# A change to a kernel

A Trainium2 kernel in raw Bass. Each change is traced through the code before it is run; then its result is given, and at the end why.

## The inputs

From the reference program:

~~~python
D_MODEL = 1024
BATCH = 1
SEQ = 256
DEPTH = 2
HEAD_DIM = 64
MOBA_HEADS = D_MODEL // (2 * HEAD_DIM)
MOBA_BLOCK = 256
MOBA_TOPK = 3
NSA_HEADS = D_MODEL // (2 * HEAD_DIM)
NSA_KV_GROUPS = 2
NSA_HEADS_PER_GROUP = NSA_HEADS // NSA_KV_GROUPS
NSA_CMP_BLOCK = 32
NSA_CMP_STRIDE = 16
NSA_CMP_HIDDEN = 256
NSA_SLC_BLOCK = 64
NSA_TOPN = 16
NSA_WINDOW = 512
NSA_FORCE_SCORE = 1e6
FOX_HEADS = D_MODEL // HEAD_DIM
D_FF = 4 * D_MODEL
REL_BUCKETS = 32
REL_MAX_DISTANCE = 1024
QUERY_BLOCK = 128
SEQ_ALIGN = MOBA_BLOCK
RMS_EPS = 1e-5
NEG_INF = -1e30
MOBA_W = MOBA_HEADS * HEAD_DIM
NSA_W = NSA_HEADS * HEAD_DIM
NSA_KV_W = NSA_KV_GROUPS * HEAD_DIM
EVEN_SPLITS = (MOBA_W, MOBA_W, MOBA_W, NSA_W) + (NSA_KV_W,) * 6 + (3 * NSA_HEADS,)
EVEN_IN = sum(EVEN_SPLITS)
FOX_W = FOX_HEADS * HEAD_DIM
ODD_SPLITS = (FOX_W, FOX_W, FOX_W, FOX_HEADS)
ODD_IN = sum(ODD_SPLITS)
N_BIAS_HEADS = MOBA_HEADS + NSA_HEADS
DEPTH_2 = 1
D_MIX = D_MODEL
D_POOL = D_MIX // 2
Q_BLOCK = 128
def setup_inputs(seed=0):
    out = dict(first_inputs(seed))
    for name, value in second_inputs(seed + 1).items():
        if name != "x":
            out[name + "_2"] = value
    return out
def setup_inputs(seed=0):
    import zlib
    import numpy as np
    out = dict(_drawn_inputs(seed))
    spreads = {}
    factors = {'mix_norm': 5.207,
     'cmp_pos_k': 8.0,
     'final_norm': 2.842,
     'b_ada_2': 2.908,
     'g_ffn1_2': 7.293,
     'g_mix_2': 4.866,
     'pool_scale_2': 6.509,
     'g_ffn2_2': 7.564}
    for name, (base, spread) in spreads.items():
        noise = np.random.default_rng([zlib.crc32(name.encode()), seed]).standard_normal(out[name].shape)
        drawn = base * np.exp(spread * noise) if base else spread * noise
        out[name] = jnp.asarray(drawn.astype(out[name].dtype))
    for name, factor in factors.items():
        out[name] = (out[name] * factor).astype(out[name].dtype)
    return out
~~~

## The kernel

This version passes the check below. Parts that the changes do not touch are left out, as marked.

~~~python
from contextlib import ExitStack
from functools import partial
import numpy as np
import concourse.bass as bass
from concourse import mybir
F32 = mybir.dt.float32
F32R = mybir.dt.float32r
ALU = mybir.AluOpType
ACT = mybir.ActivationFunctionType
AX_X = mybir.AxisListType.X
P = 128
T = 256
TT = T // P
D = 1024
KT = D // P
HD = 64
HEADS = 8
UNIT = 2048
HALF = UNIT // 2
RING = 4
FF1 = 4096 // T
FF2 = 2816 // T
N_CMP = 15
# ... lines 24 to 33 stand in the diff
    ("out_even", 4), ("mlp0", 2 * FF1),
    ("v_fox", 4), ("qk_fox", 8), ("out_fox", 4), ("mlp1", 2 * FF1),
    ("glu0", 3 * FF2), ("uv_dil", 4), ("qk_dil", 4), ("out_dil", 4), ("glu1", 3 * FF2),
]
FIRST = {}
N_UNITS = 0
for _name, _n in PHASES:
    FIRST[_name] = N_UNITS
    N_UNITS += _n
CMP_UNITS = 4
COLS = {}
N_COLS = 0
for _name, _n in [("ident", P), ("mix0", 8), ("mlp0", 8), ("mix1", 8), ("mlp1", 8), ("gf1", 8), ("gmix", 8), ("gf2", 8),
                  ("final", 8), ("pool_scale", 4), ("pos", 32), ("row_ok", 2), ("b_ada", N_ADA), ("tri", P), ("cmp_w2", 256),
                  ("w_pool", 512), ("w_forget", 128)]:
    COLS[_name] = N_COLS
    N_COLS += _n
VW = {"even": 12 * HD, "fox": 16 * HD, "dil": 8 * HD}
BANK_A = (0, 1, 3, 6)
BANK_B = (4, 7, 2, 5)
BANK_S, BANK_PT = 6, 3
EVEN, FOX, DIL = (0, 24), (24, 40), (40, 48)
N_HEADS = DIL[1]
CMP_COL = 2 * N_HEADS
class Tick:
    def __init__(self, tag, j, u, part, parts):
        self.tag, self.j, self.u, self.part, self.parts = tag, j, u, part, parts
        self.s, self.t, self.pv, self.closed = [], [], [], []
        done = part + 1 if parts <= 2 or (tag.startswith("out") and j == 2) else (part + 1) // 2
        self.halves = 2 * (self.u + 2) + (2 if parts == 1 else done)
    def at(self, tag, j, part):
        return (self.tag, self.j, self.part) == (tag, j, part)
def plan(units, heads_at, lag_t=3.8, lag_pv=1.4):
    ticks = []
    now = 0.0
    scored, turned = [], []
    for tag, j, parts, length in units:
        for part in range(2 if tag.startswith("out") and j == 2 else parts):
            tick = Tick(tag, j, FIRST[tag] + j, part, parts)
            begin = now
            for i, where in heads_at.items():
                if where == (tag, j, part):
                    tick.s.append(i)
                    scored.append((begin, i))
                    now += 0.4
            if scored and scored[0][0] + lag_t <= begin:
                tick.t.append(scored.pop(0)[1])
                if tick.t[0] % 2:
                    turned.append((begin, tick.t[0]))
                now += 0.2
            if len(turned) >= 2 and turned[1][0] + lag_pv <= begin:
                tick.pv += [turned.pop(0)[1], turned.pop(0)[1]]
                now += 1.3
            now += length / parts
            ticks.append(tick)
    assert not scored and not turned, (scored, turned)
    assert all(any(i in tick.s for tick in ticks) for i in heads_at)
    return ticks
def close_tiles(ticks, first, tiles_before=0):
    for tick in ticks:
        tick.closed = [tiles_before + (i - first) // 2 for i in tick.pv if i >= first and i % 2 == 1]
    for tick, later, last in reversed(list(zip(ticks, ticks[1:], ticks[2:]))):
        if len(tick.closed) == 2:
            later.closed = [tick.closed.pop()] + later.closed
    return ticks
MLP_ORDER = [("A", 0), ("A", 1)] + [f for j in range(FF1 - 2) for f in (("F", j + 2), ("R", j))] + [("R", FF1 - 2), ("R", FF1 - 1)]
GLU_ORDER = ([("A", 0), ("A", 1)] + [f for j in range(FF2 - 1) for f in (("G", j + 1), ("U", j + 1), ("D", j))] + [("D", FF2 - 1)])
def spread(first, where):
    return {first + n: w for n, w in enumerate(where)}
F_LEN, R_LEN = 5.74, 5.44
EVEN_UNITS = ([("v_even", j, 2, R_LEN) for j in (2, 3)] + [("kcvc", 0, 2, F_LEN), ("kskw", 0, 2, F_LEN), ("nq0", 0, 2, F_LEN),
              ("nq1", 0, 4, F_LEN), ("qm0", 0, 4, F_LEN), ("km0", 0, 4, F_LEN), ("km1", 0, 4, F_LEN), ("qm1", 0, 4, F_LEN)]
              + [("out_even", j, 4, R_LEN) for j in range(3)])
EVEN_TICKS = plan(EVEN_UNITS, spread(EVEN[0], [
    ("nq1", 0, 1), ("nq1", 0, 2), ("nq1", 0, 3), ("qm0", 0, 0), ("qm0", 0, 1), ("qm0", 0, 2), ("qm0", 0, 3),
    ("km0", 0, 0), ("km0", 0, 1), ("km0", 0, 2), ("km0", 0, 3), ("km1", 0, 0), ("km1", 0, 1), ("km1", 0, 2),
    ("km1", 0, 3), ("qm1", 0, 0), ("qm1", 0, 1), ("qm1", 0, 2), ("qm1", 0, 3), ("out_even", 0, 0),
    ("out_even", 0, 1), ("out_even", 0, 2), ("out_even", 0, 3), ("out_even", 1, 0)]))
# ... lines 112 to 135 left out
def build(nc, stream, ada, cols, x, c_row, rel_table, rel_pick, dil_bias, pool_mat, b_forget, final_norm, g_final, out):
    ctx = ExitStack()
    with ctx:
# ... lines 139 to 193 left out
        rpick = place("rpick", [33, REL], at=soft_at)
        rrow = place("rrow", [16, REL], at=soft_at + 2048)
# ... lines 196 to 217 left out
        relt = place("relt", [33, 16])
# ... lines 219 to 235 left out
        ps = [ctx.enter_context(nc.psum_tensor(f"bank{i}", [P, 512], F32)) for i in range(8)]
        rel_dram = nc.dram_tensor("rel_scratch", (16, REL + 1), F32)
# ... lines 238 to 242 left out
        pick_landed = sem("pick_landed")
# ... lines 244 to 270 left out
        pool_step = sem("pool_step")
        masked = sem("masked")
        zeros_set = sem("zeros_set")
        rel_rows = sem("rel_rows")
        rel_rows_sb = sem("rel_rows_sb")
        rel_stored = sem("rel_stored")
# ... lines 277 to 428 left out
        MLP_BANKS = ((4, 7), (2, 5))
        GATE_BANKS, UP_BANKS = (2, 5), (4, 7)
        ADA_OF = {"mlp0": (0, 30), "mlp1": (30, 48), "glu0": (48, N_ADA)}
        def ada_pieces(name, j):
            if name not in ADA_OF:
                return range(0)
            (first, last), j0, n = ADA_OF[name], *{"mlp0": (3, FF1 - 3), "mlp1": (3, FF1 - 5), "glu0": (1, FF2 - 3)}[name]
            if j < j0:
                return range(0)
            return range(first + (last - first) * min(j - j0, n) // n, first + (last - first) * min(j - j0 + 1, n) // n)
        block = ctx.enter_context(nc.Block())
        @block.sync
        def _(sp):
            sp.dma_start(h[:, 0, :], x[0:P, :]).then_inc(x_landed[0], 16)
            sp.dma_start(h[:, 1, :], x[P:T, :]).then_inc(x_landed[1], 16)
            for u in range(N_UNITS):
                if u >= RING:
                    sp.wait_ge(unit_used, u - RING + 1)
                for part in range(2):
                    part_ = slice(HALF * part, HALF * part + HALF)
                    sp.dma_start(raw[:, u % RING, part_], stream[u][:, part_]).then_inc(raw_landed[u % RING][part], 16)
                if u == FIRST["qm0"] + 2:
                    sp.wait_ge(cmp_used, 2)
                    for half in range(2):
                        sp.dma_start(cmpw[:, half, :], stream[N_UNITS + 2 + half]).then_inc(cmp_landed[2 + half], 16)
                if u == RING - 1:
                    sp.dma_start(par[:, COLS["pool_scale"]:N_COLS], cols[:, COLS["pool_scale"]:N_COLS]).then_inc(par_landed, 16)
                if u in (RING - 1, RING + 1):
                    half = (u - RING + 1) // 2
                    sp.dma_start(cmpw[:, half, :], stream[N_UNITS + half]).then_inc(cmp_landed[half], 16)
            for t in range(TT):
                for k in range(2):
                    quarter = slice(512 + 256 * k, 768 + 256 * k)
                    sp.wait_ge(out_ready, 2 * t + k + 1)
                    sp.dma_start(out[t * P:(t + 1) * P, quarter], tok[:, t, quarter]).then_inc(out_stored, 16)
            sp.wait_ge(out_stored, 128)
        POOL_ROUNDS = {"gf1": FIRST["glu0"] + 1, "gmix": FIRST["uv_dil"] + 1, "gf2": FIRST["glu1"] + 1}
        def wait_raw(engine, u, part):
            engine.wait_ge(raw_landed[u % RING][part], 16 * (u // RING + 1))
        @block.gpsimd
        def _(pool):
            def zeros(tiles, before):
                pool.memset(k_lo2[HD:P, tiles, 0, :].bitcast(F32), 0.0).then_inc(zeros_ready, 1)
                pool.wait_ge(zeros_ready, before + 1)
                pool.memset(k_lo2[0:HD, tiles, 1, :].bitcast(F32), 0.0).then_inc(zeros_ready, 1)
                pool.wait_ge(zeros_ready, before + 2)
            def scale(first, last):
                for i in range(first, last):
                    pool.wait_ge(weight_ready, i + 1)
                    for t, lo, hi in ((1, 0, 256), (0, 256, 384)):
                        p_ = prob[:, i % 4, lo:hi]
                        gate = 1.0 if heads[i][5] is None else gates[:, t, heads[i][5]:heads[i][5] + 1]
                        ins = pool.tensor_scalar(p_, p_, wgt[:, 2 * i + t:2 * i + t + 1], gate, ALU.mult, ALU.mult)
                    ins.then_inc(probs_scaled, 1)
            def mask(c):
                pool.wait_ge(cum_landed[c], 16)
                four = slice(4 * c, 4 * c + 4)
                tri = pc_("tri", P).unsqueeze(1).to_broadcast([P, 4, P])
                pool.tensor_tensor(cum_early[:, four, :], cum_row[:, four, 0:P], tri, ALU.add).then_inc(masked, 1)
                pool.tensor_tensor(cum_row[:, four, P:T], cum_row[:, four, P:T], tri, ALU.add).then_inc(masked, 1)
            def modulation_weights(first, last):
                for p in range(first, last):
                    if p >= ADA_BUFS:
                        pool.wait_ge(ada_done, p - ADA_BUFS + 1)
                    pool.dma_start(ada_raw[:, p % ADA_BUFS, :], ada[p]).then_inc(ada_landed[p % ADA_BUFS], 16)
            def silu_input():
                pool.dma_start(silu_row[:, :], c_row.partition_broadcast(P)).then_inc(c_landed, 16)
            def round_half(name):
                u = POOL_ROUNDS[name]
                wait_raw(pool, u, 1)
                pool.wait_ge(hi_ready, 2 * u + 1)
                pool.tensor_copy(w_hi[:, u % RING, HALF:UNIT], raw[:, u % RING, HALF:UNIT]).then_inc(hi_ready, 1)
            def store_gate(j):
                pool.wait_ge(gain_ready, j + 1)
                pool.dma_start(bass.AP(gate_dram, j * D, [[KT, P], [1, KT]]), gatec[:, KT * j:KT * j + KT]).then_inc(gate_stored, 16)
            def gate_rows(j):
                pool.wait_ge(gate_stored, 16 * j + 16)
# ... lines 506 to 518 stand in the diff
            pool.dma_start(rel_band[:, HEADS:16, :], bass.AP(rel_dram, HEADS * (REL + 1), [[1, P], [REL + 1, HEADS], [1, T]])).then_inc(rel_landed[0], 16)
            pool.wait_ge(unit_used, FIRST["kskw"])
            pool.dma_start(rel_band[:, 0:HEADS, :], bass.AP(rel_dram, 0, [[1, P], [REL + 1, HEADS], [1, T]])).then_inc(rel_landed[1], 16)
            scale(*EVEN)
            pool.wait_ge(bank_turned, TURN["mlp0"] + 8)
            zeros(slice(6, 8), 2)
            pool.wait_ge(unit_used, FIRST["mlp0"] + 3)
            silu_input()
            modulation_weights(*ADA_OF["mlp0"])
            pool.wait_ge(ada_done, ADA_OF["mlp0"][1])
            pool.wait_ge(bank_turned, TURN["mix1"] + 8)
            pool.wait_ge(cum_ready, 1)
            pool.dma_start(cum_dram[:, :], cum[:, :]).then_inc(cum_stored, 16)
            pool.wait_ge(cum_stored, 16)
            pool.wait_ge(par_landed, 16)
            def forget_gates(c):
                if c > 0:
                    pool.wait_ge(unit_used, FIRST["qk_fox"] + c - 1)
                pool.dma_start(cum_row[:, 4 * c:4 * c + 4, :], bass.AP(cum_dram, 4 * c * T, [[0, P], [T, 4], [1, T]])).then_inc(cum_landed[c], 16)
            forget_gates(0)
            mask(0)
            forget_gates(1)
            mask(1)
            forget_gates(2)
            forget_gates(3)
            scale(FOX[0], FOX[0] + 2)
            mask(2)
            scale(FOX[0] + 2, FOX[0] + 6)
            mask(3)
            scale(FOX[0] + 6, FOX[1])
            pool.wait_ge(bank_turned, TURN["mlp1"] + 8)
            pool.wait_ge(unit_used, FIRST["mlp1"] + 3)
            silu_input()
            pool.dma_start(row[:, :], final_norm.partition_broadcast(P)).then_inc(row_landed, 16)
            pool.wait_ge(row_landed, 16)
            pool.tensor_tensor(gate_row[:, :], row[:, :], row[:, :], ALU.mult).then_inc(gain_squared, 1)
            modulation_weights(ADA_OF["mlp1"][0], ADA_OF["mlp1"][1] + ADA_BUFS)
            store_gate(0)
            round_half("gf1")
            pool.wait_ge(bank_turned, TURN["gf1"] + 8)
            pool.wait_ge(unit_used, FIRST["glu0"] + 3)
            gate_rows(0)
            store_gate(1)
            modulation_weights(ADA_OF["mlp1"][1] + ADA_BUFS, N_ADA)
            pool.dma_start(dil_b[:, :, :], dil_bias).then_inc(dil_landed, 16)
            pool.dma_start(poolm[:, :, :, :], pool_mat).then_inc(dil_landed, 16)
            pool.wait_ge(h_final, 4)
            pool.dma_start(row[:, :], g_final.partition_broadcast(P)).then_inc(row_landed, 16)
            round_half("gmix")
            pool.wait_ge(bank_turned, TURN["gmix"] + 8)
            gate_rows(1)
            store_gate(2)
            scale(*DIL)
            round_half("gf2")
            pool.wait_ge(bank_turned, TURN["gf2"] + 8)
            pool.wait_ge(unit_used, FIRST["glu1"] + 3)
            gate_rows(2)
        @block.scalar
        def _(act):
            steps = [0]
            def chain(ins):
                steps[0] += 1
                ins.then_inc(act_step, 1)
                act.wait_ge(act_step, steps[0])
            halves = [0]
            def left_to_pool(name):
                assert halves[0] == 2 * POOL_ROUNDS[name] + 1
                halves[0] += 1
            def round_half():
                if halves[0] < 2 * N_UNITS:
                    u, part = halves[0] // 2, halves[0] % 2
                    wait_raw(act, u, part)
                    if part == 0 and u - 1 in POOL_ROUNDS.values():
                        act.wait_ge(hi_ready, 2 * u)
                    part_ = slice(HALF * part, HALF * part + HALF)
                    nc.scalar.activation(w_hi[:, u % RING, part_], raw[:, u % RING, part_], ACT.Copy).then_inc(hi_ready, 1)
                    halves[0] += 1
            def advance(upto):
                while halves[0] < 2 * min(upto, N_UNITS):
# ... lines 598 to 622 left out
            def turned(name, t, gain, shift=None, chunks=(0, 1, 2, 3)):
                m = TURN[name] + 4 * t
                ts = slice(t * P, (t + 1) * P)
                for c in chunks:
# ... lines 627 to 645 left out
                    if shift is not None:
# ... lines 647 to 650 left out
                        ins = nc.scalar.activation(a_hi[:, 2 * c:2 * c + 2, ts], shifted[:, c, :, :], ACT.Copy)
                    ins.then_inc(act_high, 1)
            def scale(name, t):
# ... lines 654 to 656 left out
                for who, c1 in scaled_parts(name, t):
                    if who == "act":
                        nc.scalar.activation(tok[:, t, c0:c1], h[:, t, c0:c1], ACT.Copy, scale=inv).then_inc(rows_scaled_act, 1)
# ... lines 660 to 698 left out
            def stack(key):
# ... lines 700 to 706 left out
                for b in range(2):
                    src = ps[bank][HD * b:HD * b + HD, :].rearrange("p (a b) -> p a b", a=2)
                    for half in ((b, 1 - b) if keys else (b,)):
                        ins = nc.scalar.activation(two[HD * half:HD * half + HD, tile:tile + 2, b, :], src, ACT.Copy,
                                                   scale=1.0 if keys else -0.125)
                    ins.then_inc(feat_hi, 1)
            def pairs(v):
                act.wait_ge(unit_used, FIRST["kcvc"] + 1)
                for g in range(2):
                    src = ps[4][HD * g:HD * g + HD, v * T:(v + 1) * T]
                    nc.scalar.activation(pair[0:HD, v, g, :], src, ACT.Copy)
                    ins = nc.scalar.activation(pair[HD:P, v, g, 0:T - 1], src[:, 1:T], ACT.Copy)
                ins.then_inc(pairs_taken, 1)
            def values(kind, which):
                act.wait_ge(unit_used, FIRST[V_PHASE[kind]] + 4)
                for t, bank, w, c0 in [value_moves(kind)[k] for k in which]:
                    nc.scalar.activation(v_cols(kind, t, c0, w), ps[bank][:, 0:w], ACT.Copy).then_inc(values_act, 1)
            def mixer(kind, ticks, extras):
                prev = None
                for tick in ticks:
# ... lines 727 to 732 left out
                    for j in tick.t:
                        if j % 2 == 0:
# ... lines 735 to 737 left out
                            nc.scalar.activation(probT[:, j % TURNED, :], ps[BANK_PT][:, 0:SW], ACT.Copy).then_inc(probsT_act, 1)
# ... lines 739 to 748 left out
                    if prev is not None:
                        for n in prev.closed:
                            m, bank, c0 = TILES[kind][n]
                            if kind == "even" and n < 4:
                                act.wait_ge(cpv_done, n // 2 + 1)
                            else:
                                act.wait_ge(pv_done, n + dict(even=NSA - 8, fox=FOX[0], dil=DIL[0])[kind] // 2 + 1)
                            nc.scalar.activation(q_two[:, m, 0, :], ps[bank][:, c0:c0 + T], ACT.Copy).then_inc(tile_hi, 1)
                    prev = tick
            def begin(name, gated=False):
                u0 = FIRST[name]
                width = T if gated else 2 * T
                for t in range(TT):
                    if t == 0:
                        act.wait_ge(rows_done, BEGIN[name] + 1)
                    else:
                        act.wait_ge(unit_used, u0 + 2)
                    nc.scalar.activation(hid_act[:, 1 + t, 0:width], ps[BEGIN_BANKS[t]][:, 0:width],
                                         ACT.Silu if gated else ACT.Relu).then_inc(row_act, 1)
                    if t == 0:
                        for half in range(4):
                            round_half()
                for n, bank in enumerate(HIDDEN_BANKS[name]):
                    act.wait_ge(hid_turned, 2 * BEGIN[name] + 2)
                    nc.scalar.activation(hid_hi[:, n, :], ps[bank][:, :], ACT.Copy).then_inc(act_feat, 1)
            def rests(slot, banks, done, first_halves, units):
                for nt, bank in enumerate(banks):
                    if nt == 0:
                        act.wait_ge(half_done, first_halves)
                    else:
                        act.wait_ge(unit_used, units)
                    nc.scalar.activation(cross[:, slot, nt, :], ps[bank][:, T:2 * T], ACT.Copy).then_inc(done, 1)
            def mlp(name):
                u0 = FIRST[name]
                begin(name)
                for n, (kind, j) in enumerate(MLP_ORDER[:-1]):
                    if kind == "R" and j + 2 < FF1:
                        j += 2
                        x = act_feat_before[name] + j
                        act.wait_ge(hid_ready, x * 3 + 2)
                        chain(nc.scalar.activation(hid_act[:, j % 3, :], hid_act[:, j % 3, :], ACT.Relu))
                        chain(nc.scalar.activation(hid_f[:, :], hid_act[:, j % 3, :], ACT.Square))
                        nc.scalar.activation(hid_hi[:, j % 3, :], hid_f[:, :], ACT.Copy).then_inc(act_feat, 1)
                    if n >= 2:
                        advance(u0 + n + 3)
                    if kind == "F":
                        x = act_feat_before[name] + j
                        if j > 2:
                            act.wait_ge(hid_ready, (x - 1) * 3 + 2)
                        rests(0, MLP_BANKS[j % 2], crossed, HALF_BEFORE[name] + j - 1, u0 + n + 1)
                        if j == 3:
                            silu_of_c(1 if name == "mlp0" else 2)
            def glu(name):
                u0 = FIRST[name]
                begin(name, True)
                for n, (kind, j) in enumerate(GLU_ORDER[:-1]):
                    if kind == "U":
                        act.wait_ge(gate_summed, GLU_BEFORE[name] + 2 * j)
                        nc.scalar.activation(hid_act[:, j % 3, :], hid_act[:, j % 3, :], ACT.Silu).then_inc(act_feat, 1)
                    if n >= 2:
                        advance(u0 + n + 3)
                    if kind == "G":
                        if j > 1:
                            act.wait_ge(gate_summed, GLU_BEFORE[name] + 2 * (j - 1))
                        rests(0, GATE_BANKS, crossed, HALF_BEFORE[name] + 2 * j - 1, u0 + n + 1)
                    if kind == "U":
                        if j > 1:
                            act.wait_ge(up_summed, GLU_BEFORE[name] + 2 * (j - 1))
                        rests(1, UP_BANKS, up_crossed, HALF_BEFORE[name] + 2 * j, u0 + n + 1)
            def silu_of_c(n):
                act.wait_ge(c_landed, 16 * n)
                nc.scalar.activation(silu_row[:, :], silu_row[:, :], ACT.Silu).then_inc(silu_ready, 1)
            act.dma_start(par[:, 0:COLS["pool_scale"]], cols[:, 0:COLS["pool_scale"]]).then_inc(norms_landed, 16)
            act.wait_ge(dve_step, 1)
            nc.scalar.activation(stat[:, 10, :], stat[:, 9, :], ACT.Sqrt)
            gain0 = pc_("mix0", KT)
            act.wait_ge(x_landed[0], 16)
            nc.scalar.activation(tok[:, 0, 0:512], h[:, 0, 0:512], ACT.Square, scale=1.0 / 32, accum_out=stat[:, 0, 0:1]).then_inc(sumsq, 2)
            root("mix0", 0)
            square_half("mix0", 1, 0)
            square_half("mix0", 1, 1)
            root("mix0", 1)
            round_half()
            act.wait_ge(norms_landed, 16)
            turned("mix0", 0, gain0, chunks=(0,))
            round_half()
            turned("mix0", 1, gain0, chunks=(0,))
            turned("mix0", 0, gain0, chunks=(1,))
            round_half()
            turned("mix0", 1, gain0, chunks=(1,))
            round_half()
            for t in range(TT):
                turned("mix0", t, gain0, chunks=(2,))
            round_half()
            round_half()
            for t in range(TT):
                turned("mix0", t, gain0, chunks=(3,))
# ... lines 846 to 852 stand in the diff
                    act.wait_ge(unit_used, FIRST["v_even"] + 4)
                    for t in range(TT):
                        ins = nc.scalar.activation(gates_e[:, t, :], ps[BANK_A[2 * t + 1]][:, 256:280], ACT.Exp, scale=-1.0)
                    ins.then_inc(gates_exp, 1)
                    values("even", (1,))
                if tick.at("kcvc", 0, 1):
                    values("even", (3,))
                for v, where in enumerate((("nq1", 0, 2), ("qm0", 0, 3))):
                    if tick.at(*where):
                        act.wait_ge(cmp_used, 2 * v + 2)
                        nc.scalar.activation(hid4[:, v, :], ps[(2, 7)[v]][:, 0:256], ACT.Copy).then_inc(hidden_rows, 1)
                for v, where in enumerate((("qm0", 0, 1), ("km0", 0, 2))):
                    if tick.at(*where):
                        act.wait_ge(hidden_turned, v + 1)
                        nc.scalar.activation(hidc_e[:, v, :, 0:30], ps[(2, 7)[v]][:, 0:64].rearrange("p (h n) -> p h n", h=2)[:, :, 0:30],
                                             ACT.Exp, scale=-1.0).then_inc(hidden_exp, 1)
                if tick.at("qm0", 0, 3):
                    act.wait_ge(ck_done, 1)
                    nc.scalar.activation(kc[:, :, 0, 0:15], ps[2][:, 0:32].rearrange("p (g n) -> p g n", g=2)[:, :, 0:15],
                                         ACT.Copy).then_inc(kc_hi, 1)
                if tick.at("km0", 0, 0):
                    act.wait_ge(crows, 1)
                    nc.scalar.activation(score_rows[:, :, :], ps[2][:, :].rearrange("p (g t) -> p g t", g=2), ACT.Copy).then_inc(crows_sb, 1)
                if tick.at("km1", 0, 0):
                    act.wait_ge(cshifted, 1)
                    nc.scalar.activation(pc[:, :, 0:15], pc[:, :, 0:15], ACT.Exp, scale=-1.0).then_inc(cprobs, 1)
                if tick.at("km1", 0, 3):
                    act.wait_ge(cv_done, 1)
                    nc.scalar.activation(vcmp[0:15, :, :], ps[7][0:15, 256:384], ACT.Copy).then_inc(vcmp_ready, 1)
                for c, where in enumerate(CT_AT):
                    if tick.at(*where):
                        act.wait_ge(cprobsT, c + 1)
                        nc.scalar.activation(pcT[c][0:15, :, :], ps[(2, 7, 2, 7)[c]][0:15, :].rearrange("p (a b) -> p a b", a=2),
                                             ACT.Copy).then_inc(cprobsT_sb, 1)
            mixer("even", EVEN_TICKS, even_extras)
            norm_turn("mlp0", pc_("mlp0", KT))
            mlp("mlp0")
            norm_turn("mix1", pc_("mix1", KT))
            advance(FIRST["v_fox"] + 4)
            def fox_extras(tick):
                if tick.at("v_fox", 2, 1):
                    act.wait_ge(fz_taken, 1)
                    chain(nc.scalar.activation(fz[:, 2, :], fz[:, 1, :], ACT.Exp))
                    nc.scalar.activation(fz[:, 3, :], fz[:, 2, :], ACT.Ln, bias=1.0).then_inc(fz_exp, 1)
                    nc.scalar.activation(stat[:, 10, :], stat[:, 9, :], ACT.Exp)
                if tick.at("qk_fox", 0, 0):
                    values("fox", (1,))
                if tick.at("qk_fox", 0, 1):
                    values("fox", (3,))
            mixer("fox", FOX_TICKS, fox_extras)
            norm_turn("mlp1", pc_("mlp1", KT))
            mlp("mlp1")
            act.wait_ge(gain_ready, 2)
            fused_turn("gf1", gainc[:, 0:KT], modc[:, 0:KT])
            glu("glu0")
            gated_turn("gmix", gainc[:, KT:2 * KT], modc[:, 3 * KT:4 * KT])
            advance(FIRST["uv_dil"] + 4)
            def dil_extras(tick):
                if tick.at("uv_dil", 2, 1):
                    nc.scalar.activation(stat[:, 10, :], stat[:, 9, :], ACT.Exp)
                if tick.at("qk_dil", 0, 0):
                    act.wait_ge(unit_used, FIRST["uv_dil"] + 4)
                    for t in range(TT):
                        nc.scalar.activation(u_rows[:, t, :], ps[BANK_A[2 * t]][:, :], ACT.Copy).then_inc(u_taken, 1)
                if tick.at("qk_dil", 0, 1):
                    for c in range(2):
                        act.wait_ge(pooled_done, c + 1)
                        nc.scalar.activation(pooledT[:, 2 * c:2 * c + 2, :], ps[(7, 2)[c]][:, :].rearrange("p (g t) -> p g t", g=2),
                                             ACT.Copy).then_inc(pooled_taken, 1)
                if tick.at("qk_dil", 1, 1):
                    act.wait_ge(par_landed, 16)
                    for c in range(2):
                        act.wait_ge(y_done, c + 1)
                        for k in range(2):
                            m = 2 * c + k
                            ins = nc.scalar.activation(q_two[:, 4 + m, 0, :], ps[(7, 2)[c]][:, k * T:(k + 1) * T],
                                                       ACT.Identity, scale=pc_("pool_scale", 1, m))
# ... lines 930 to 934 left out
            for t in range(TT):
# ... lines 936 to 938 left out
                for k in range(2):
                    quarter = slice(256 * k, 256 * k + 256)
                    nc.scalar.activation(tok[:, t, quarter], ada_raw[:, t, quarter], ACT.Copy, scale=stat[:, 7, t:t + 1]).then_inc(out_ready_act, 1)
# ... lines 942 to 1423 left out
        def _(pe):
# ... lines 1425 to 1572 left out
                else:
                    units = 17 + 2 * ((i - DIL[0]) // 4)
                return 2 * units - 1 + heads[i][2]
            def scores(kind, i, first):
                qt_, kt_, b = heads[i][:3]
                if i == first:
                    pe.wait_ge(values_act, VALUES[kind][0])
                    pe.wait_ge(values_dve, VALUES[kind][1])
                    if kind == "even":
                        pe.wait_ge(gates_exp, 1)
                pe.wait_ge(feat_taken, stacked(i))
                if i >= 1:
                    pe.wait_ge(logits_ready, i)
                bank = ps[BANK_S]
                for t, lo, w in ((1, 0, 256), (0, 256, 128)):
                    qs = q_two[:, qt_, b, t * P:(t + 1) * P]
                    nc.tensor.matmul(bank[:, lo:lo + w], qs, k_two[:, kt_, b, 0:w], start=(t == 1), stop=False)
                    ins = nc.tensor.matmul(bank[:, lo:lo + w], qs, k_lo2[:, kt_, b, 0:w], start=False, stop=(t == 0))
                ins.then_inc(scores_done, 1)
            def turn_probs(j):
                pe.wait_ge(probs_scaled, j + 1)
                if j >= 1:
                    pe.wait_ge(probsT_dve if j % 2 == 0 else probsT_act, (j + 1) // 2)
                for c, src in enumerate((256, 0, 128)):
                    ins = nc.tensor.transpose(ps[BANK_PT][:, c * P:(c + 1) * P], prob[:, j % 4, src:src + P], ident)
                ins.then_inc(probsT_done, 1)
            def products(kind, i):
                ob, c0 = out_col(i)
                opens = heads[i][7]
                pe.wait_ge(probsT_act, i // 2 + 1)
                pe.wait_ge(probsT_dve, i // 2 + 1)
                if i >= NSA:
                    n = (i - NSA) // 2 if kind == "even" else (i - (FOX if kind == "fox" else DIL)[0]) // 2
                    if kind == "even":
                        pe.wait_ge(tile_split, (2, 4, 5, 6)[n])
                    elif n >= 2:
                        pe.wait_ge(tile_split, TILES_BEFORE[kind] + n - 1)
                for block, lo, hi in ((0, 0, T), (1, T, SW)):
                    for half in range(2):
                        j = i - 1 + half
                        ins = nc.tensor.matmul(ps[ob][HD * half:HD * half + HD, c0 + block * P:c0 + T], v_cols(kind, block, heads[j][3], HD),
                                               probT[:, j % TURNED, lo:hi], start=opens and block == 0, stop=i >= NSA and block == 1)
                ins.then_inc(pv_done, 1)
            OUT_TILE = {"even": (4, 6, 0, 2), "fox": (0, 2, 4, 6), "dil": (4, 6, 0, 2)}
            def out_part(kind, j, part, parts=4):
                u = FIRST["out_" + kind] + j
                m = OUT_TILE[kind][j]
                if part == 0 and kind == "dil" and j < 2:
                    pe.wait_ge(y_split, 2 if j == 0 else j + 1)
                elif part == 0:
                    pe.wait_ge(tile_split, TILES_BEFORE[kind] + 2 * ((j - 2 if kind == "dil" else j) + 1))
                if part == 0 and j == 0:
                    pe.wait_ge(feat_taken, 2 * {"even": 6, "fox": 14, "dil": 18}[kind])
                if part == 1 and j == 0:
                    pe.wait_ge(feat_taken, 2 * {"even": 7, "fox": 15, "dil": 19}[kind])
                row_part(u, BANK_B, lambda k: q_two[:, m + k, 0, :], lambda k: q_two[:, m + k, 1, :], D, j == 0, j == 3,
                         part, parts, by_rows=j >= 2, sums=j == 3)
            def value_part(name, phase, j, part, parts, width=D):
                if part == 0:
                    pe.wait_ge(act_split, split_no(name, 1, j))
                row_part(FIRST[phase] + j, BANK_A, lambda k: a_hi[:, 2 * j + k, :], lambda k: a_lo[:, 2 * j + k, :], width, False, j == 3,
                         part, parts)
            def stacked_feature(tick):
                n = STACK_NO[(tick.tag, tick.j)]
                if tick.part == 0 and n >= 2:
                    pe.wait_ge(feat_taken, 2 * (n - 1))
                feature_part(tick.u, STACKS[(tick.tag, tick.j)][0], tick.part, tick.parts)
            def mixer(kind, ticks, first, extras, unit):
                for tick in ticks:
                    for i in tick.s:
                        scores(kind, i, first)
                    for j in tick.t:
                        turn_probs(j)
                    for i in tick.pv:
                        products(kind, i)
                    extras(tick)
                    unit(tick)
# ... lines 1650 to 1655 stand in the diff
            turn_rows("mix0", 1)
            first_value(0, 0, 0, "h")
            first_value(0, 0, 0, "rl")
            first_value(0, 0, 1, "hlr")
            first_value(0, 1, 0, "hr")
            first_value(0, 1, 1, "hr")
            first_value(0, 1, 0, "l")
            first_value(0, 1, 1, "l").then_inc(unit_used, 1)
            for k in range(2):
# ... lines 1665 to 1673 stand in the diff
                    pe.wait_ge(vcmp_ready, 1)
                for m in (4 + 2 * n, 5 + 2 * n):
                    for half in range(2):
                        hh = 2 * (m - 4) + half
                        ins = nc.tensor.matmul(ps[n][HD * half:HD * half + HD, m % 2 * T:m % 2 * T + T], vcmp[0:15, hh // 4, :],
                                               pcT[hh // 2][0:15, hh % 2, :], start=False, stop=m % 2 == 1)
                ins.then_inc(cpv_done, 1)
            def compress(v, half):
                if v == 1:
                    pe.wait_ge(feat_taken, 2 * STACK_NO[("nq0", 0)] + 2)
                pe.wait_ge(blocks_ready, v + 1)
                pe.wait_ge(cmp_landed[2 * v + half], 16)
                wr = cmpw[:, half, :].rearrange("p (k c) -> p k c", k=8)
                for k in range(8):
                    row_ = 32 * (k % 4)
                    ins = nc.tensor.matmul(ps[(2, 7)[v]][row_:row_ + 32, 0:256], blk[:, v, 8 * half + k, :], wr[:, k, :],
                                           start=(half == 0 and k < 4), stop=(half == 1 and k >= 4))
                ins.then_inc(cmp_used, 1)
            def even_extras(tick):
                for c, where in enumerate(CMP_AT):
                    if tick.at(*where):
                        compress(c // 2, c % 2)
                for v, where in enumerate((("qm0", 0, 0), ("km0", 0, 1))):
                    if tick.at(*where):
                        pe.wait_ge(hidden_rows, v + 1)
                        for ht in range(2):
                            ins = nc.tensor.matmul(ps[(2, 7)[v]][:, 32 * ht:32 * ht + 30], hid4[:, v, ht * P:(ht + 1) * P],
                                                   four_rows[:, 0:30], start=True, stop=True)
                        ins.then_inc(hidden_turned, 1)
                if tick.at("qm0", 0, 3):
                    pe.wait_ge(hidc_ready, 1)
                    pe.wait_ge(par_landed, 16)
                    for half in range(2):
                        for g in range(2):
                            for ht in range(2):
                                ins = nc.tensor.matmul(ps[2][HD * half:HD * half + HD, 16 * g:16 * g + 15], cw2[:, 0, ht, :],
                                                       hidc[:, 0, ht, 15 * g:15 * g + 15], start=(ht == 0), stop=(ht == 1))
                    ins.then_inc(ck_done, 1)
                if tick.at("km0", 0, 0):
                    pe.wait_ge(kc_ready, 1)
                    for g in range(2):
                        for c in range(4):
                            ins = nc.tensor.matmul(ps[2][32 * c:32 * c + 32, g * T:(g + 1) * T], kc[:, g, :, :].rearrange("p a b -> p (a b)").bitcast(F32),
                                                   q_two[:, 4 + c, g, :].bitcast(F32), start=True, stop=True)
                    ins.then_inc(crows, 1)
                if tick.at("km0", 0, 1):
                    pe.wait_ge(crows_sb, 1)
                    for g in range(2):
                        for t in range(TT):
                            ins = nc.tensor.transpose(ps[2][:, t * T + g * P:t * T + g * P + P], score_rows[:, g, t * P:(t + 1) * P], ident)
                    ins.then_inc(cscores, 1)
                if tick.at("km1", 0, 2):
                    pe.wait_ge(hidc_ready, 2)
                    for g in range(2):
                        for ht in range(2):
                            ins = nc.tensor.matmul(ps[7][0:15, 256 + HD * g:256 + HD * g + HD], hidc[:, 1, ht, 15 * g:15 * g + 15],
                                                   cw2[:, 1, ht, :], start=(ht == 0), stop=(ht == 1))
                    ins.then_inc(cv_done, 1)
                for c, where in enumerate(CT_AT):
                    if tick.at(*where):
                        pe.wait_ge(cscaled, 1)
                        if c == 1:
                            pe.wait_ge(vcmp_ready, 1)
                        elif c > 1:
                            pe.wait_ge(cprobsT_sb, c - 1)
                        for k in range(4):
                            hh, t = 2 * c + k // 2, k % 2
                            ins = nc.tensor.transpose(ps[(2, 7, 2, 7)[c]][0:15, k * P:(k + 1) * P], pc[:, 8 * t + hh, 0:15], ident)
                        ins.then_inc(cprobsT, 1)
                if tick.at(*CMP_FIRST):
                    compressed_heads(0)
                if NSA - 1 in tick.pv:
                    compressed_heads(1)
            def even_unit(tick):
                tag, j, part, u = tick.tag, tick.j, tick.part, tick.u
                if tag == "v_even":
                    value_part("mix0", "v_even", j, part, 2, V1W)
                elif tag == "kcvc":
# ... lines 1752 to 1863 left out
def shape_constants():
# ... lines 1865 to 1872 left out
    rel_pick = pick(np.arange(REL) - P + 1)
# ... lines 1874 to 1887 left out
    return rel_pick, tri, dil, pool, row_ok
def lay_out(a):
# ... lines 1890 to 1933 left out
    rel_pick, tri, dil, pool, row_ok = shape_constants()
    w2s = np.stack([a[n][0].reshape(2, P, HD) for n in ("cmp_k_w2", "cmp_v_w2")]).transpose(2, 0, 1, 3).reshape(P, 256)
    cols = np.concatenate([
        np.eye(P, dtype=np.float32), col(a["mix_norm"][0]), col(a["mlp_norm"][0]), col(a["mix_norm"][1]), col(a["mlp_norm"][1]),
# ... lines 1938 to 1942 left out
    return {
        "stream": stream, "ada": np.concatenate(ada, axis=0), "cols": cols, "x": a["x"][0], "c_row": a["c_2"][0],
        "rel_table": a["rel_bias"], "rel_pick": rel_pick, "dil_bias": dil, "pool_mat": pool,
# ... lines 1946 to 1957 left out
~~~

## The check

Each version is built for the chip and then run in the instruction-level simulator with its race detector on. The run must end, and the outputs must be finite and agree with the reference within bounds. A version can fail by a data race, a semaphore race, a deadlock, NaN or inf, wrong values, a read of memory that it has not written, or a refusal by the build. The simulator fills memory that was never written with NaN and refuses most reads of bytes that still belong to an earlier tile.

## Change 1, to the kernel above

~~~diff
--- before.py
+++ after.py
@@ -24,10 +24,11 @@
 V1W = 792
 BIG = 1e30
 SW = 384
-REL = 2 * P + T - 1
+REL = P + T - 1
+REL_A = 232
 N_ADA = 9 * KT
 ADA_BUFS = 3
-WARM = 20
+WARM = 15
 TURNED = 6
 PHASES = [
     ("v_even", 4), ("kcvc", 1), ("kskw", 1), ("nq0", 1), ("nq1", 1), ("qm0", 1), ("km0", 1), ("km1", 1), ("qm1", 1),
@@ -506,13 +507,13 @@
                 pool.dma_start(gate_row[:, :], bass.AP(gate_dram, j * D, [[0, P], [1, D]])).then_inc(gate_landed, 16)
             pool.memset(relt[32:33, :], 1.0).then_inc(pool_step, 1)
             pool.dma_start(relt[0:32, :], rel_table).then_inc(pick_landed, 16)
+            pool.dma_start(rpick[:, :], rel_pick).then_inc(pick_landed, 16)
             pool.wait_ge(x_landed[1], 16)
-            pool.dma_start(rpick[:, :], rel_pick).then_inc(pick_landed, 16)
             pool.dma_start(bfor[:, :], b_forget).then_inc(bfor_landed, 16)
             pool.wait_ge(pool_step, 1)
             pool.wait_ge(lo_ready, 6)
             zeros(slice(0, 6), 0)
-            pool.wait_ge(rel_rows_sb, 1)
+            pool.wait_ge(rel_rows_sb, 2)
             pool.dma_start(rel_dram[:, 0:REL], rrow[:, :]).then_inc(rel_stored, 16)
             pool.wait_ge(rel_stored, 16)
             pool.wait_ge(unit_used, 3)
@@ -846,7 +847,8 @@
             round_half()
             round_half()
             act.wait_ge(rel_rows, 1)
-            nc.scalar.activation(rrow[:, :], ps[4][0:16, 0:REL], ACT.Copy).then_inc(rel_rows_sb, 1)
+            nc.scalar.activation(rrow[:, 0:REL_A], ps[1][0:16, 512 - REL_A:512], ACT.Copy).then_inc(rel_rows_sb, 1)
+            nc.scalar.activation(rrow[:, REL_A:REL], ps[6][0:16, 512 - REL_A:512 - REL_A + REL - REL_A], ACT.Copy).then_inc(rel_rows_sb, 1)
             advance(FIRST["v_even"] + 4)
             def even_extras(tick):
                 if tick.at("kcvc", 0, 0):
@@ -1650,6 +1652,11 @@
             pe.wait_ge(zeros_set, 1)
             for _n in range(WARM):
                 nc.tensor.matmul(ps[0][:, 0:P], probT[:, 0, 0:P], probT[:, 0, 0:P], start=True, stop=True)
+            pe.wait_ge(pick_landed, 32)
+            pe.wait_ge(pool_step, 1)
+            nc.tensor.matmul(ps[1][0:16, 512 - REL_A:512], relt[:, :], rpick[:, 0:REL_A], start=True, stop=True)
+            nc.tensor.matmul(ps[6][0:16, 512 - REL_A:512 - REL_A + REL - REL_A], relt[:, :], rpick[:, REL_A:REL],
+                             start=True, stop=True).then_inc(rel_rows, 1)
             pe.wait_ge(norms_landed, 16)
             turn_rows("mix0", 0)
             first_value = partial(opening, "mix0", "v_even", width=V1W)
@@ -1665,9 +1672,6 @@
                 for t in range(TT):
                     ins = first_value(1, t, k)
             ins.then_inc(unit_used, 1)
-            pe.wait_ge(pick_landed, 32)
-            pe.wait_ge(pool_step, 1)
-            nc.tensor.matmul(ps[4][0:16, 0:REL], relt[:, :], rpick[:, :], start=True, stop=True).then_inc(rel_rows, 1)
             def compressed_heads(n):
                 pe.wait_ge(cprobsT_sb, 2 * n + 2)
                 if n == 0:
~~~

### Trace

1. The diff in order.
   - Constants: `REL` goes from 511 to 383, `REL_A = 232` is new, and `WARM` goes from 20 to 15.
   - Pool: the `rpick` DMA moves ahead of `x_landed[1]`, and the `rel_rows_sb` wait goes from 1 to 2.
   - ACT: one copy from `ps[4]` becomes two, from `ps[1]` columns 280:512 and `ps[6]` columns 280:431. Each increments `rel_rows_sb`.
   - PE, before the opening: waits on `pick_landed` and `pool_step`, and two matmuls into banks 1 and 6. The second increments `rel_rows`.
   - PE, after the first value units: the old `ps[4]` matmul and its waits are removed.

2. Is a table of 383 wide enough? The band read is `[[1, P], [REL + 1, HEADS], [1, T]]`. Within a row the address is p + t, which starts at 0 and ends at 127 + 255 = 382. Columns written by `rel_dram[:, 0:REL]` are 0..382. The head pitch `REL + 1` = 384 matches the tensor's `(16, REL + 1)` declaration. `rel_pick` still starts at distance -127, so column 0 keeps its meaning. The last head, 15, begins at 5760 and ends at 6142, inside 6144. This closes exactly.

3. SBUF extents: `rpick` is 383 × 4 = 1532 bytes at `soft_at`, and `rrow` starts 2048 bytes on, so they do not overlap. The halves 0:232 and 232:383 cover `rrow` without a gap. The printed lines do not name the other tenants of `soft_at`. The early `rpick` DMA now lacks the `x_landed[1]` wait, but that wait announces an input load into `h`, and nothing printed shows an earlier use of the soft region.

4. Are the matmul operands written? `relt[32:33]` comes from the memset that increments `pool_step`, and `relt[0:32]` and `rpick` from two DMAs adding 16 each to `pick_landed`. PE waits for 1 and for 32. Two DMAs share the semaphore, but 32 is the full total, so no partial completion meets the wait. K = 33 on both sides, and the output has 16 partitions. Output widths are 232 and 151 fp32, each within one bank. The operands are legal and ready.

5. Can the new PE waits close a cycle? Pool issues the memset and both DMAs before any wait, so PE gets both counts. ACT's copies wait for `rel_rows`, which needs only those counts and `zeros_set`, already awaited there. Pool then waits for 2 on `rel_rows_sb`, and ACT issues exactly two increments. No cycle.

6. Do the value matmuls erase the relative rows? `BANK_A = (0, 1, 3, 6)` and `V1W = 792`, so token tile 0 uses 512 columns of bank 0 and 280 of bank 1, and tile 1 uses bank 3 and 280 of bank 6. The later code agrees: gates are read from `ps[BANK_A[2 * t + 1]][:, 256:280]`. The relative rows begin at column 280. By the Trainium skill's PSUM page, a matmul with `first_mm` clears the written bits over the bank but not the data. Columns 280 onward therefore keep their values through the value group. The numbers are not harmed by the later clear, and the value group's own start cannot be spoiled by the relative matmuls ahead of it on the same queue.

7. Disjoint columns do not settle engine access. What orders ACT's reads of banks 1 and 6 against PE's value writes to those banks? ACT reads after `act.wait_ge(rel_rows, 1)`. That orders them after the relative matmuls only. The value matmuls come later on PE:
   - `first_value(0, 0, ...)` writes banks 0 and 1.
   - `first_value(0, 1, ...)` writes banks 3 and 6.
   - `first_value(1, t, k)` writes them again.
   - `value_part` for j = 2 and 3 writes them from the even mixer.

8. Does PE wait for something ACT emits after its copies? Count the `round_half()` calls before them: one before `norms_landed`, then three among chunks 0 and 1, two around chunk 2, and two after chunk 3, at the hunk. With UNIT rounded in two halves, eight calls make `hi_ready` 8, covering units 0 through 3. The check for left-out calls is the statement `advance(FIRST["v_even"] + 4)` after the copies, whose target is 8 halves; the printed eight already reach it.
   - First trip: unit 0 needs halves 1 and 2, emitted long before.
   - Middle trip: unit 2 needs its rounded halves and the split of chunk 2, turned by ACT before the copies.
   - Last trip: unit 3 needs halves 7 and 8 and the split of chunk 3. ACT's `turned("mix0", t, gain0, chunks=(3,))` also precedes the copies.
   
   So nothing ACT produces after its reads holds PE back for units 0 to 3. On PE, `values_act` and `gates_exp` guard only the later scores.

9. Could the reverse order hold, with ACT waiting until the value units finish? The semaphore awaited just before the copies is `rel_rows`, already 1 before `turn_rows("mix0", 0)`. The first `unit_used` wait ACT shows here is `act.wait_ge(unit_used, FIRST["v_even"] + 4)`, inside `even_extras`, after the copies. ACT finishes rounding unit 3 and reads at once, while PE has units outstanding that need those very last halves. Unit 3's writes to columns 0:280 of banks 1 and 6 are thus unordered with ACT's reads of partitions 0:16 there.

10. Does the removed placement explain the difference? Before, the result lay in bank 4, outside `BANK_A`, so the value units left it alone. The change puts the rows beside open accumulation groups. The skill's PSUM page states that a TensorE write and a ScalarE read in one bank × 32-partition quadrant collide even at disjoint columns, and asks for guarding by bank and quadrant. Partitions 0:16 lie in quadrant 0, which every value matmul writes.

11. Remaining places: `WARM = 15` only shortens bank 0 matmuls. The scores in bank 6 wait for `values_act`, whose moves follow the copies on ACT, so that reuse is ordered. The DRAM store waits for both halves, and the band loads follow `rel_stored`.

12. Ranking: table size, operands, counts and data survival hold. The one fault is the missing order between PE's value writes (unit 3 at least) and ACT's two copies in banks 1 and 6. It exists on every schedule as a missing order and is likely to overlap in time. The forecast is a PSUM bank conflict, reported as a data race. The remaining doubt is whether disjoint columns of one bank are let through.

Verdict before the run: it fails with a data race (chance of passing: 23 in 100).

### Result

The version failed with a data race.

~~~text
PsumBankConflict: PSUM bank conflict (core 0): Activation READ(bank1) and the earlier PE WRITE(bank1) both use PSUM bank 1, partitions 0-31, and nothing orders them: the earlier instruction is PE instruction #75 and engine Activation is only synchronized with PE instructions through #33.
Prior Instruction I-5799 :  PE Matmult out=[dt.float32@bank1_set:[[512, 128], [1, 280]]] in=[dt.float32r@w_hi_51_set+3352:[[8192, 128], [1, 280]], dt.float32r@a_two_52_set+2816:[[4096, 128], [1, 128]]] start_tensor_calc=False stop_tensor_calc=False tile_size=(128, 128) tile_position=(0, 0) 
Current Instruction I-1087 : ACT Activation wait:S[rel_rows]>=1 out=[dt.float32@rrow_88_set:[[383, 16], [1, 232]]] in=[dt.float32@bank1_set+280:[[512, 16], [1, 232]], 0, 1, 0] func=ActivationFunctionType.Copy  update:S[rel_rows_sb]++1
~~~

## Trying a fix

Steps 7 to 10 found this fault: Activation's bank 1 read is the `REL_A`-wide copy, PE #75 a 280-column value write. Synchronization through #33 fits 15 warm, 2 relative and likely 16 turning matmuls. A wait for both copies before the first value write also covers bank 6.

~~~diff
--- before.py
+++ after.py
@@ -1662,4 +1662,5 @@
             first_value = partial(opening, "mix0", "v_even", width=V1W)
             turn_rows("mix0", 1)
+            pe.wait_ge(rel_rows_sb, 2)
             first_value(0, 0, 0, "h")
             first_value(0, 0, 0, "rl")
~~~

Two increments require both copies, so every value write to banks 1 and 6 follows ACT's reads. The new risk is a cycle: ACT must reach its copies without any value product. Of PE's work, its printed turning needs only both `turn_rows` calls, units 0 to 3 fill a free ring, and the limit at #33 agrees. PE now waits for all turning before its first value matmul. A fault hidden behind the first, perhaps at `soft_at`, is the main remaining doubt. Chance of passing: 85 in 100.

The patched version passed the check.

The pass confirms that one wait orders both banks, with no cycle; the patched version was not run on a chip. The patch cures the fault but adds more order than needed: since the copies stay behind ACT's turns and its rounding of units 0 to 3, no value product can overlap that work. Copying right after the first `round_half()`, with the wait kept, looks narrower. The early relative products remain. The 16 turning matmuls and the free path to the copies rested on left-out lines.

## Why change 1 failed

The deciding rule is on the Trainium skill's PSUM page: engines must be ordered per bank and 32-partition quadrant, and disjoint columns do not replace that order.

The result on a chip can be harmed: the same page says that overlap of a TensorE write and a ScalarE read raises `PSUM_COLLISION`, and the reader mostly gets wrong data. Whether these two overlap in time was not run.

The trace in hindsight. The forecast was right. Steps 7 to 10 decided it and hold. The recounts hold too: 127 + 255 = 382, 15 × 384 + 382 = 6142, 232 + 151 = 383, and eight `round_half()` calls. Step 9 dwelt on unit 3, while step 7 lists the earlier writes as well. The message settles the doubt in step 12: disjoint columns are not let through. The bank 6 copy had the same gap by the code, though the message names bank 1, and the patched version orders both. Steps 3, 7 and 8 leaned partly on left-out lines (`soft_at`, `opening`, `turned`).

To carry over. When a change lets two engines use one PSUM bank, check that their accesses to the same 32-partition quadrant of it, reads included, are ordered against each other, since disjoint columns protect the data from overwriting but not the access.
